# A change to a kernel

A Trainium2 kernel in raw Bass. Each change is traced through the code before it is run; then its result is given, and at the end why.

## The inputs

From the reference program:

~~~python
D_MODEL = 1024
BATCH = 1
SEQ = 256
DEPTH = 1
SB_HEADS = 8
SB_HEAD_DIM = 64
MLA_HEADS = 8
QK_NOPE_DIM = 64
QK_ROPE_DIM = 32
V_HEAD_DIM = 64
Q_LORA_RANK = 256
KV_LORA_RANK = 128
SB_WIDTH = SB_HEADS * SB_HEAD_DIM
MLA_WIDTH = MLA_HEADS * V_HEAD_DIM
D_MIX = SB_WIDTH + MLA_WIDTH
IN_COLS = 3 * SB_WIDTH + Q_LORA_RANK + KV_LORA_RANK + QK_ROPE_DIM
D_FF = 2816
CONV_WIDTH = 3
PLE_DIM = 256
Q_BLOCK = 128
ROPE_THETA = 10000.0
NORM_EPS = 1e-6
MAX_POS_OFFSET = 4096
CHUNK = 64
D_MIX_2 = D_MODEL
C_CONV = D_MIX_2 // 4
CONV_WIDTH_2 = 31
N_HEADS = 8
HEAD_DIM = 64
D_ATT = N_HEADS * HEAD_DIM
D_Q_LAT = 256
D_KV_LAT = 128
IDX_HEADS = 8
IDX_DIM = 64
TOPK_MAX = 256
C_POOL = D_MIX_2 // 4
POOL_WINDOWS = (2, 4, 8, 16)
POOL_GROUP = C_POOL // 4
N_GROUPS = 4
EXPERTS_PER_GROUP = 8
N_EXPERTS = N_GROUPS * EXPERTS_PER_GROUP
D_EXPERT = 512
MOE_BLOCK = 128
EPS = 1e-6
IN_SPLITS = (C_CONV, C_CONV, D_Q_LAT, D_KV_LAT, IDX_HEADS * IDX_DIM, IDX_DIM, IDX_HEADS, C_POOL)
def setup_inputs(seed=0):
    out = dict(first_inputs(seed))
    for name, value in second_inputs(seed + 1).items():
        if name != "x":
            out[name + "_2"] = value
    return out
def setup_inputs(seed=0):
    import zlib
    import numpy as np
    out = dict(_drawn_inputs(seed))
    spreads = {}
    factors = {'conv_b': 6.183,
     'g_ple_gate': 5.526,
     'b_ple_gate': 8.0,
     'norm1_g_2': 8.0,
     'conv_b_2': 52.749,
     'conv_ln_g_2': 8.0,
     'conv_ln_b_2': 50.986,
     'q_norm_g_2': 8.0,
     'kv_norm_g_2': 8.0,
     'w_uq_2': 3.159,
     'w_uk_2': 3.061,
     'pool_scale_2': 5.623,
     'norm2_g_2': 5.33,
     'router_g_b_2': 8.0,
     'router_e_b_2': 8.0}
    for name, (base, spread) in spreads.items():
        noise = np.random.default_rng([zlib.crc32(name.encode()), seed]).standard_normal(out[name].shape)
        drawn = base * np.exp(spread * noise) if base else spread * noise
        out[name] = __import__('jax').numpy.asarray(drawn.astype(out[name].dtype))
    for name, factor in factors.items():
        out[name] = (out[name] * factor).astype(out[name].dtype)
    return out
~~~

## The kernel

This version passes the check below. Parts that the changes do not touch are left out, as marked.

~~~python
import math
import concourse.bass as bass
from concourse import mybir
from contextlib import ExitStack
import numpy as np
F32 = mybir.dt.float32
F32R = mybir.dt.float32r
I32 = mybir.dt.int32
ALU = mybir.AluOpType
ACT = mybir.ActivationFunctionType
AX = mybir.AxisListType
S = 256
NE = 32
RING = 6
SLOT = 4096
# ... lines 16 to 18 left out
OUTSIDE = -3.0e38
# ... lines 20 to 31 left out
CON = {}
NCON = 0
for _n, _c in CONSTS:
    CON[_n] = (NCON, _c)
    NCON += _c
STREAMS = ["win", "wqkv", "wo", "wup", "wdown", "wple", "wgate", "modw", "win2", "wsm2", "wout2", "exps"]
class Queue:
    def __init__(self, sem, serial=False):
        self.sem, self.count, self.items, self.serial = sem, 0, [], serial
# ... lines 41 to 46 stand in the diff
    def dma(self, fn, sem, value, *waits):
        self.items.append((waits, fn, sem, 16))
        return (sem, value)
    def emit(self, eng):
        seen = {}
        def wait(w):
# ... lines 53 to 59 left out
            if v > seen.get(id(sem), 0):
                eng.wait_ge(sem, v)
                seen[id(sem)] = v
        for waits, fn, sem, by in self.items:
            for w in waits:
                wait(w)
            ins = fn(eng)
            if sem is not None:
                ins.then_inc(sem, by)
def build(nc, A, out):
    with ExitStack() as ctx:
        def sb(name, shape, dt=F32):
# ... lines 72 to 75 left out
        xT = sb("xT", [128, 2048])
        with nc.sbuf_tensor("fr_h", [128, 2048], F32R) as fr_h:
            pass
        hT = sb("hT", [128, 2048])
        sq = sb("sq", [128, 2048])
        yT = sb("yT", [128, 2048])
        with nc.sbuf_tensor("fr", [128, 17408], F32R) as fr:
            pass
        ar = sb("ar", [128, 17408])
        cols = sb("cols", [128, NCOLS])
        con = sb("con", [128, NCON])
        flag = sb("flag", [128, 1], I32)
        rb = sb("rb", [128, 2, S])
        sd = sb("sd", [128, 2, S])
        misc = sb("misc", [128, 384])
        ps = ctx.enter_context(nc.psum_tensor("ps", [128, 8, 512], F32))
# ... lines 92 to 96 left out
        def load(name, dst, src, *waits):
            return sp.dma(lambda e: e.dma_start(dst, src), sem(f"s_{name}"), 16, *waits)
        def col(name, k=0, n=1):
            o = COL[name][0] + k
            return cols[:, o:o + n]
# ... lines 102 to 104 left out
        def tile(buf, k, o=0):
            return buf[:, o + k * S:o + (k + 1) * S]
        def bank(b, lo=0, hi=512):
            return ps[:, b, lo:hi]
# ... lines 109 to 111 left out
        class Slot:
            def __init__(self, src, n, extra=None):
                if extra is not None:
                    at, name, waits = extra
                    self.i, self.mem = None, ar[:, at:at + n]
                    self.ready = load(name, self.mem, src, waits)
# ... lines 118 to 124 left out
            def ap(self, lo, n):
                return self.mem[:, lo:lo + n]
            def free(self, token):
                if self.i is not None:
                    freed[self.i] = token
        def stream(name, j, n=SLOT, extra=None):
            return Slot(A[name][j][:, 0:n], n, extra)
        read = [None] * 8
        nextb = [0]
        def take():
            b = nextb[0] % 8
            nextb[0] += 1
            return b
        def mm(o, l, r, start, stop, *waits, inc=0):
            return pe(lambda e: e.matmul(o, l, r, start=start, stop=stop, skip_group_check=True), *waits, inc=inc)
        def chain(o, pairs, *waits, first=True):
            n = len(pairs)
            for k, p in enumerate(pairs):
                t = mm(o, p[0], p[1], first and k == 0, k == n - 1, list(waits) if k == 0 else None,
                       p[2] if len(p) > 2 else None, inc=int(k == n - 1))
            return t
        def a_copy(o, i, *w, scale=1.0):
            return act(lambda e: e.activation(o, i, ACT.Copy, scale=scale), *w)
        def a_fn(o, i, f, *w, **kw):
            return act(lambda e: e.activation(o, i, f, **kw), *w)
        def v_copy(o, i, *w):
            return dve(lambda e: e.tensor_copy(o, i), *w)
        def v_tt(o, a, b, op, *w):
            return dve(lambda e: e.tensor_tensor(o, a, b, op), *w)
        def v_ts(o, a, s1, s2, op0, op1, *w):
            if op1 is None:
                return dve(lambda e: e.tensor_scalar(o, a, s1, None, op0), *w)
            return dve(lambda e: e.tensor_scalar(o, a, s1, s2, op0, op1), *w)
        def v_stt(o, a, s, b, op0, op1, *w):
# ... lines 159 to 177 stand in the diff
            return r, dve(lambda e: e.reciprocal(r, sd[:, which, :]), t)
        def apply_norm(dst, src, gain, nt, r, t_r, *waits, at=0):
            out_t = []
            for k in range(nt):
                out_t.append(v_stt(tile(dst, k, at), tile(src, k), gain(k), r, ALU.mult, ALU.mult, t_r, d_cols, *waits))
            return out_t
        class Norm:
# ... lines 185 to 187 left out
            def square(self, i, src, *waits):
                return a_fn(sq[:, i * 512:(i + 1) * 512], src, ACT.Square, self.t if i == 0 else None, *waits)
            def add(self, i, tok):
                for n in range(2):
                    k = 2 * i + n
                    self.t = mm(bank(self.b, 0, S), ones, tile(sq, k), k == 0, k == 7, tok, read[self.b] if k == 0 else None,
                                d_con, inc=int(n == 1))
            def end(self):
# ... lines 196 to 204 stand in the diff
                read[b] = t
# ... lines 206 to 298 stand in the diff
            v = ap.rearrange("p (h n) -> p h n", n=384)
            ts = []
            for h in range(2):
                x = v[:, h, :].rearrange("p (c t) -> p c t", t=128)[:, 0:3:2, :]
                ts.append(pool(lambda e, x=x: e.affine_select(out=x, in_=x, pattern=[[0, 2], [1, 128]], base=-1,
                               channel_multiplier=-1, compare_op=ALU.is_ge, fill=0.0), *w))
            return ts
        OB = (6, 7)
        def weighted(i, src, v, t_src, t_vv, obank):
            for par in range(2):
                h = 2 * i + par
                o = ps[64 * par:64 * par + 64, obank, (i % 2) * S:(i % 2) * S + S]
                mm(o, ar[:, v + 64 * h:v + 64 * h + 64], src[:, par * 384:par * 384 + 256], True, False,
                   t_src, t_vv, read[obank] if i % 2 == 0 else None)
                t = mm(o[:, 128:256], ar[:, v + 512 + 64 * h:v + 512 + 64 * h + 64], src[:, par * 384 + 256:par * 384 + 384],
                       False, True, inc=1)
            return t
        def two(b):
# ... lines 317 to 332 stand in the diff
            t_a = a_fn(a, a, ACT.Exp, t_a, scale=-1.0)
# ... lines 334 to 347 stand in the diff
            wt = pair(wT, i)
# ... lines 349 to 442 stand in the diff
                t1 = dve(lambda e: e.tensor_reduce(m[:, 0:2], s2[:, :, 0:128], AX.X, ALU.max), t, ptok.get(i - 2))
                t2 = dve(lambda e: e.tensor_reduce(m[:, 2:4], s2[:, :, 128:384], AX.X, ALU.max), t)
                t3 = v_ts(m[:, 4:8], m[:, 0:4], -scale, None, ALU.mult, None, t1, t2)
# ... lines 446 to 453 left out
                for par in range(2):
                    for lo, hi, c in ((0, 128, par), (128, 384, 2 + par)):
                        x = s[:, par * 384 + lo:par * 384 + hi]
# ... lines 457 to 464 stand in the diff
                        o = ps[:, b + par, n * 128:n * 128 + 128]
# ... lines 466 to 483 stand in the diff
                q, k = qm + S * h, km + S * h
                mm(ps[:, b + par, 0:128], ar[0:96, q:q + 128], ar[0:96, k:k + 128], True, True,
                   t_qm, t_km, t_kmr, read[b], read[b + 1])
# ... lines 487 to 514 stand in the diff
                    b = take()
                    chain(bank(b, 0, S), tiles_of(w, 256 * i, src=src, toks=toks), w.ready, read[b])
# ... lines 517 to 534 stand in the diff
            return low(lo, src, hi.bitcast(F32), ALU.subtract, t)
        wp_n, wp_free = [0], [None] * 4
        def weight_parts(src, low, *waits):
# ... lines 538 to 541 left out
            return i, h, l, split(src, h, l, low, wp_free[i], tx if i >= 2 else None, *waits)
# ... lines 543 to 545 left out
        th = apply_norm(hT, xT, lambda k: col("g_pre_ffn", k), 8, r, t_r)
# ... lines 547 to 551 left out
        def activate(j, bs, t):
            bufs = []
# ... lines 554 to 597 left out
        DB = (4, 5, 6, 7)
        nm, sqd = Norm(0, 0), []
        for j in range(6):
            nk = 4 if j < 5 else 2
            w = stream("wdown", j, nk * 1024)
            for k in range(nk):
                f = 4 * j + k
                fh, fl = tile(fr, f, FH), tile(fr, f, FL)
                for m in range(8):
# ... lines 607 to 615 left out
                    if f == 21 and m % 2 == 1:
                        sqd.append(nm.square(m // 2, bank(DB[m // 2]), t))
            w.free(t)
# ... lines 619 to 625 stand in the diff
        w = stream("wple", 0, 2048)
        nextb[0] = 0
        t_e = []
# ... lines 629 to 636 left out
        nm = Norm(0, 5)
        banks, ts, sqd, tts = [], [], None, []
# ... lines 639 to 656 left out
        r, t_r = nm.end()
        nx, t_x = Norm(1, 6), []
# ... lines 659 to 678 left out
        qu, qabs, vd, score, rel = 3904, 4928, 6976, 8000, 8384
        work, madd = 10432, 10816
        pu, p2, p4, p8, p16, pmx = 11200, 11744, 12288, 12832, 13104, 13376
        sA, wT = 13888, 15424
# ... lines 683 to 685 left out
        th = modulated(1, 0, "norm1_g", r_x)
# ... lines 687 to 693 left out
        read[bg] = tg = a_fn(ar[:, ctmp:ctmp + 512], bank(bg), ACT.Sigmoid, t, t_x)
        upad = ar[:, up:up + 572].rearrange("p (c t) -> p c t", t=286)
        read[bv] = t_u = v_tt(upad[:, :, 30:286], bank(bv).rearrange("p (c t) -> p c t", t=S),
                              ar[:, ctmp:ctmp + 512].rearrange("p (c t) -> p c t", t=S), ALU.mult, tg, t, t_z)
# ... lines 698 to 723 left out
        bq, bk = take(), take()
        chain(bank(bq, 0, S), tiles_of(w, 0), w.ready, read[bq])
        t1 = chain(bank(bq, S, 512), tiles_of(w, 128))
# ... lines 727 to 729 left out
        read[bq] = t1 = a_copy(yT[:, 0:512], bank(bq), t1)
        tk = a_copy(yT[:, 512:768], bank(bk, 0, S), t)
        a_copy(ar[0:64, kiz:kiz + S], ps[0:64, bk, S:512], t, t_z2)
        read[bk] = t_ki = a_copy(ar[64:128, kiz + S:kiz + 512], ps[64:128, bk, S:512], t, t_z2)
# ... lines 734 to 736 left out
        chain(bank(b, 0, S), tiles_of(w, 0, ncol=264), w.ready, read[b])
        t = chain(bank(b, S, 512), tiles_of(w, 128, ncol=264))
        puv = ar[:, pu:pu + 544].rearrange("p (c t) -> p c t", t=272)
        read[b] = t_pu = a_copy(puv[:, :, 16:272], bank(b).rearrange("p (c t) -> p c t", t=S), t, t_z3)
# ... lines 741 to 746 left out
        read[b] = t_wi = a_copy(wi, ps[:, b, 0:16], t)
# ... lines 748 to 750 left out
        t2 = p_tt(pview(p2, 2)[:, :, 16:272], puv[:, :, 16:272], puv[:, :, 15:271], ALU.add, t_pu)
# ... lines 752 to 758 left out
        for lo, src, c in ((0, p2, 0), (64, p4, 0), (0, p8, 1), (64, p16, 1)):
# ... lines 760 to 764 left out
        r, t_r = norm_scale(yT[:, 0:512], 2, 256, 0, t1)
        t_cq = apply_norm(ar, yT, lambda k: col("q_norm", k), 2, r, t_r, at=cqn)
        r, t_r = norm_scale(yT[:, 512:768], 1, 128, 1, tk)
        t_ckv = v_stt(ar[:, ckvn:ckvn + S], yT[:, 512:768], col("kv_norm"), r, ALU.mult, ALU.mult, t_r)
        nextb[0] = 0
# ... lines 770 to 813 left out
        nextb[0] = 0
# ... lines 815 to 829 left out
        t_vd = []
# ... lines 831 to 840 left out
        def dsa_scores(i, b):
# ... lines 842 to 847 left out
        def dsa_mask(i, b, s, t, t_free):
# ... lines 849 to 853 left out
        def conv_norm():
            b = 6
            t = chain(bank(b, 0, S), [(ones, tile(ar, k, cacc)) for k in range(2)], tcv, read[b])
            read[b] = t = a_copy(rb[:, 0, :], bank(b, 0, S), t, t_cq, scale=1.0 / 256)
            tds = [v_tt(tile(ar, c, cacc), tile(ar, c, cacc), rb[:, 0, :], ALU.subtract, t) for c in range(2)]
            r, t_r = norm_scale(ar[:, cacc:cacc + 512], 2, 256, 1, tds, t_ckv)
            tds = [v_tt(tile(ar, c, cacc), tile(ar, c, cacc), r, ALU.mult, t_r) for c in range(2)]
# ... lines 861 to 871 stand in the diff
        for c in range(2):
            t_p = a_fn(tile(yT, 6 + c), bank(b, S * c, S * c + S), ACT.Copy, t, scale=col("pool_scale", c))
        read[b] = t_p
        t_arena = [t, t_at, tcv, t_pm]
        conv_norm()
        nextb[0] = 0
        toks = [t_mix[0], t_mix[1], t_at[0], t_at[0], t_at[1], t_at[1], t_p, t_p]
        banks, ts = project("wout2", yT, toks)
        nx, tt = Norm(1, take()), []
# ... lines 881 to 887 left out
        t_x = tt
        th = modulated(4, 3, "norm2_g", r_x)
        b = take()
        for j in range(2):
            t = chain(ps[:, b, 36 * j:36 * j + 36],
                      [(hT[:, k * S + 128 * j:k * S + 128 * j + 128], rw[:, 36 * k:36 * k + 36], th[k]) for k in range(8)], read[b], t_rw)
# ... lines 894 to 900 stand in the diff
            go += 2 * n
            return o
        go = 80
# ... lines 904 to 908 left out
        def softmax_small(x, n, t):
# ... lines 910 to 914 left out
            t1 = dve(lambda e: e.tensor_reduce(s_[:, :, 0], d, AX.X, ALU.add), t)
            t1 = dve(lambda e: e.reciprocal(s_, s_), t1)
            return d, v_tt(d, d, bc(s_, n), ALU.mult, t1)
        def first_max(p, n, t):
            m, t = rmax(p, t)
            k = alloc(n)
            t1 = v_tt(k, p, bc(m, n), ALU.is_equal, t)
# ... lines 922 to 945 left out
        t1 = v_tt(den, m1, m2, ALU.add, t)
        t1 = dve(lambda e: e.reciprocal(den, den), t1)
        t1 = v_tt(den, den, gmax, ALU.mult, t1)
        msk = alloc(8)
        t_msk = v_tt(msk, oh1, oh2, ALU.add, t)
        t2 = v_tt(oh1, oh1, bc(m1, 8), ALU.mult, t, t_msk)
        t3 = v_tt(oh2, oh2, bc(m2, 8), ALU.mult, t, t_msk)
        t2 = v_tt(oh1, oh1, oh2, ALU.add, t2, t3)
        t2 = v_tt(oh1, oh1, bc(den, 8), ALU.mult, t2, t1)
        G = alloc(32)
# ... lines 956 to 987 left out
        for lo, hi in ((0, 4), (4, 32)):
# ... lines 989 to 995 left out
        read[rk] = t
# ... lines 997 to 1081 left out
        tt = add_experts(t)
# ... lines 1083 to 1085 left out
        def overflow(pe, act, dve, sp):
# ... lines 1087 to 1093 left out
            def omm(o, l, r, start, stop, *waits, inc=0):
                return pe(lambda e: e.matmul(o, l, r, start=start, stop=stop, skip_group_check=True), *waits, inc=inc)
# ... lines 1096 to 1169 left out
        nextb[0] = 0
        r, t_r = norm_scale(xT[:, :], 8, 1024, 0, tt)
        tt = apply_norm(yT, xT, lambda k: col("final_g", k), 8, r, t_r)
# ... lines 1173 to 1194 left out
def _rows(w):
    k, n = w.shape
    return w.reshape(k // 128, 128, n).transpose(1, 0, 2)
# ... lines 1198 to 1203 left out
def lay_out(I):
    L = {k: np.asarray(v) for k, v in I.items()}
# ... lines 1206 to 1208 left out
    A = {}
# ... lines 1210 to 1235 left out
        for half in range(2):
# ... lines 1237 to 1241 left out
    }
    A["con"] = np.concatenate([np.asarray(consts[n_], np.float32) for n_, _ in CONSTS], 1)
    w = L["w_in"]
    kr = w[:, 1920:1952]
# ... lines 1246 to 1255 stand in the diff
    w = L["w_up"]
    A["wup"] = _slots([np.concatenate([w[:, 256 * i:256 * i + 256], w[:, 2816 + 256 * i:2816 + 256 * i + 256]], 1) for i in range(11)])
    A["wdown"] = _slots([L["w_down"][512 * i:512 * i + 512] for i in range(6)])
    A["wple"] = _slots([L["w_ple"]])
# ... lines 1260 to 1271 left out
    for g in range(4):
        lo = 64 * (g % 2)
# ... lines 1274 to 1278 left out
    for i, nm in enumerate(("exp_w1_2", "exp_w3_2")):
# ... lines 1280 to 1298 left out
~~~

## The check

Each version is built for the chip and then run in the instruction-level simulator with its race detector on. The run must end, and the outputs must be finite and agree with the reference within bounds. A version can fail by a data race, a semaphore race, a deadlock, NaN or inf, wrong values, a read of memory that it has not written, or a refusal by the build. The simulator fills memory that was never written with NaN and refuses most reads of bytes that still belong to an earlier tile. The race detector takes semaphore waits and drains, with what follows from them, as order. Queue order serves between TensorE's matmuls and transposes, except in the row-tile case below; on another engine it does not order a compute instruction's write after an earlier compute instruction's read, whatever the distance. It also counts as data races, when nothing orders them, two engines on one PSUM bank and 32-partition quadrant, reads included; two matmuls from different row tiles of one tiling mode into one bank and quadrant; and two Pool instructions in which different Q7 cores both read or both write the same 16 partitions, the cores being counted from each operand's start partition. A wait on an engine's compute instruction covers its earlier compute instructions. Most reads of SBUF or PSUM bytes last written under another tensor's name are refused, padding included.

## Change 1, to the kernel above

~~~diff
--- before.py
+++ after.py
@@ -41,6 +41,7 @@
     def __call__(self, fn, *waits, inc=1):
         if self.serial and self.count:
             waits += ((self.sem, self.count),)
+        waits = tuple(list(w) if isinstance(w, list) else w for w in waits)
         self.items.append((waits, fn, self.sem if inc else None, 1))
         self.count += 1 if inc else 0
         return (self.sem, self.count)
@@ -159,19 +160,19 @@
             return dve(lambda e: e.scalar_tensor_tensor(out=o, in0=a, scalar=s, in1=b, op0=op0, op1=op1), *w)
         def p_tt(o, a, b, op, *w):
             return pool(lambda e: e.tensor_tensor(o, a, b, op), *w)
-        d_x = load("x", xT[:, :], A["xT"])
         d_cols = load("cols", cols[:, :], A["cols"])
+        d_x = [load(f"x{i}", xT[:, 1024 * i:1024 * i + 1024], A["xT"][:, 1024 * i:1024 * i + 1024]) for i in range(2)]
+        w_q = stream("win", 0)
         d_con = load("con", con[:, :], A["con"])
-        pos_i = sq[:, 1024:1024 + S].bitcast(I32)
+        pos_i = ar[:, 15360:15360 + S].bitcast(I32)
         d_pos = load("pos", pos_i, A["pos"])
         ident, ntri, ones = cn("ident"), cn("ntri"), cn("ones")
         eps = misc[:, 0:1]
         t_eps = dve(lambda e: e.memset(misc[:, 0:1], EPS))
-        t_half = dve(lambda e: e.memset(misc[:, 1:2], 0.0))
-        def norm_scale(src, nt, dim, which, *waits):
-            t = a_fn(sq[:, 0:nt * S], src, ACT.Square, *waits)
-            b = take()
-            t = chain(bank(b, 0, S), [(ones, tile(sq, k)) for k in range(nt)], t, read[b], d_con)
+        def norm_scale(src, nt, dim, which, *waits, at=0, b=None):
+            t = a_fn(sq[:, at:at + nt * S], src, ACT.Square, *waits)
+            b = take() if b is None else b
+            t = chain(bank(b, 0, S), [(ones, tile(sq, k, at)) for k in range(nt)], t, read[b], d_con)
             r = rb[:, which, :]
             t = a_fn(sd[:, which, :], bank(b, 0, S), ACT.Sqrt, t, t_eps, bias=eps, scale=1.0 / dim)
             read[b] = t
@@ -196,9 +197,9 @@
                 r, d = rb[:, self.which, :], sd[:, self.which, :]
                 read[self.b] = t = a_fn(d, bank(self.b, 0, S), ACT.Sqrt, self.t, t_eps, bias=eps, scale=1.0 / 1024)
                 return r, dve(lambda e: e.reciprocal(r, d), t)
-        def residual(src_banks, gain, r, t_r, nb):
+        def residual(src_banks, gain, r, t_r, nb, fill=()):
             nx = Norm(1, nb)
-            out = []
+            out, sqd = [], []
             for i, b in enumerate(src_banks):
                 for n in range(2):
                     t = v_stt(tile(yT, 2 * i + n), bank(b, n * S, n * S + S), gain(2 * i + n), r, ALU.mult, ALU.mult, t_r, d_cols)
@@ -206,93 +207,100 @@
                 o, y = xT[:, i * 512:(i + 1) * 512], yT[:, i * 512:(i + 1) * 512]
                 t = p_tt(o, o, y, ALU.add, t)
                 out.append(t)
-                nx.add(i, nx.square(i, o, t))
+                sqd.append(nx.square(i, o, t))
+            for j in fill:
+                mod_slot(j)
+            for i in range(4):
+                nx.add(i, sqd[i])
             return out, nx.end()
-        qz, kT, vS = 0, 2048, 3072
-        sA, sB, wT = 4096, 5632, 7168
-        qm, km, vm = 8704, 10752, 12800
-        qn, kvn, cosT, sinT, rt = 13824, 14336, 14592, 14848, 15104
+        qT, kT, vS = 0, 1024, 2048
+        sA, sB, wT = 3072, 4608, 6144
+        qm, km, vm = 7680, 9728, 11776
+        qn, kvn, cosT, sinT, rt = 12800, 13312, 13568, 13824, 14080
+        cond, modp, pA, rxo = 15104, 6144, 16384, 17152
         oT = hT
-        t_qz = pool(lambda e: e.memset(ar[:, qz:qz + 2048], 0.0))
-        R = slice(64, 96)
-        pf, kk, an = ar[R, rt:rt + S], ar[R, rt + S:rt + 2 * S], ar[R, rt + 2 * S:rt + 3 * S]
-        t = v_copy(pf, pos_i[R, :], d_pos)
-        t = v_ts(pf, pf, con[R, CON["freq"][0]:CON["freq"][0] + 1], None, ALU.mult, None, t, d_con)
+        def wide(ap, n):
+            return ap.rearrange("p (o t) -> p o t", o=1).broadcast_to([128, n, ap.shape[1]])
+        def by(ap, n):
+            return ap.rearrange("p (n t) -> p n t", t=n)
+        silu_c = misc[:, 8:16]
+        t_silu = a_fn(silu_c, col("c", 0, 8), ACT.Silu, d_cols)
+        t_cond = []
+        def spread_cond(*waits):
+            c = ar[:, cond:cond + 256]
+            t = pool(lambda e: e.memset(c, 0.0), *waits)
+            t_cond.append(pool(lambda e: e.tensor_copy(by(c, 32)[:, :, 0], silu_c), t, t_silu))
+        cm = yT[:, 1536:1920]
+        t = pool(lambda e: e.memset(cm, 0.0))
+        cmv = by(cm, 128)[:, 0:3:2, :]
+        t_cm = pool(lambda e: e.affine_select(out=cmv, in_=cmv, pattern=[[0, 2], [-1, 128]], base=0,
+                    channel_multiplier=1, compare_op=ALU.is_ge, fill=OUTSIDE), t)
+        th = []
+        for k in range(8):
+            th.append(v_ts(tile(hT, k), tile(xT, k), col("g_pre_mix", k), None, ALU.mult, None, d_x[k // 4], d_cols))
+        tsq = [a_fn(sq[:, 1024 * i:1024 * i + 1024], xT[:, 1024 * i:1024 * i + 1024], ACT.Square, d_x[i]) for i in range(2)]
+        def tiles_of(w, m, nt=8, ncol=512, width=128, src=None, toks=None, at=0):
+            src, toks = (hT, th) if src is None else (src, toks)
+            return [(w.ap(k * ncol + m, width), tile(src, k, at), toks[k]) for k in range(nt)]
+        R, R2, RS = slice(64, 96), slice(64, 128), slice(96, 128)
+        pf, kk, an = ar[R2, rt:rt + S], ar[R2, rt + S:rt + 2 * S], ar[R2, rt + 2 * S:rt + 3 * S]
+        t = v_copy(pf, pos_i[R2, :], d_pos)
+        t = v_ts(pf, pf, con[R2, CON["freq"][0]:CON["freq"][0] + 1], None, ALU.mult, None, t, d_con)
         t_ang = t
         C1, C2 = 6.28125, float(np.float32(round((2 * math.pi - 6.28125) * 2 ** 21) / 2 ** 21))
         C3 = 2 * math.pi - C1 - C2
         MAGIC = 12582912.0
-        t_tab = []
+        t_tab, t_an = [], None
         for name, add, dst in (("sin", 0.0, sinT), ("cos", 0.25, cosT)):
+            o = ar[R2, dst:dst + S]
             t = v_ts(kk, pf, 1.0 / (2 * math.pi), add, ALU.mult, ALU.add, t, t_ang)
             t = v_ts(kk, kk, MAGIC, MAGIC, ALU.add, ALU.subtract, t)
-            t = v_stt(an, kk, -C1, pf, ALU.mult, ALU.add, t)
-            t = v_stt(an, kk, -C2, an, ALU.mult, ALU.add, t)
-            t = v_stt(an, kk, -C3, an, ALU.mult, ALU.add, t)
-            t = v_ts(an, an, add * 2 * math.pi, 3.1415925, ALU.add, ALU.min, t)
-            t = v_ts(an, an, -3.1415925, None, ALU.max, None, t)
-            t = a_fn(ar[R, dst:dst + S], an, ACT.Sin, t)
-            if name == "sin":
-                t = v_ts(ar[R, dst:dst + S], ar[R, dst:dst + S], con[R, CON["sign"][0]:CON["sign"][0] + 1], None,
-                         ALU.mult, None, t)
+            t = v_stt(o, kk, -C1, pf, ALU.mult, ALU.add, t)
+            t = v_stt(o, kk, -C2, o, ALU.mult, ALU.add, t)
+            t = v_stt(o, kk, -C3, o, ALU.mult, ALU.add, t)
+            t = v_ts(o, o, add * 2 * math.pi, 3.1415925, ALU.add, ALU.min, t)
+            t = v_ts(o, o, -3.1415925, None, ALU.max, None, t)
             t_tab.append(t)
-        r, t_r = norm_scale(xT[:, :], 8, 1024, 0, d_x)
-        th = apply_norm(hT, xT, lambda k: col("g_pre_mix", k), 8, r, t_r)
-        def tiles_of(w, m, nt=8, ncol=512, width=128, src=None, toks=None, at=0):
-            src, toks = (hT, th) if src is None else (src, toks)
-            return [(w.ap(k * ncol + m, width), tile(src, k, at), toks[k]) for k in range(nt)]
-        w = stream("win", 0)
+        rx0 = ar[:, rxo:rxo + S]
+        b = 0
+        def x_stats():
+            t = chain(bank(0, 0, S), [(ones, tile(sq, k), tsq[k // 4]) for k in range(8)], d_con)
+            read[0] = t = a_fn(sd[:, 0, :], bank(0, 0, S), ACT.Sqrt, t, t_eps, bias=eps, scale=1.0 / 1024)
+            return dve(lambda e: e.reciprocal(rx0, sd[:, 0, :]), t)
+        chain(bank(4, 0, S), tiles_of(w_q, 0), w_q.ready)
+        t1 = chain(bank(4, S, 512), tiles_of(w_q, 128))
+        t_rx = x_stats()
+        chain(bank(5, 0, S), tiles_of(w_q, 256))
+        t2 = chain(bank(5, S, 512), tiles_of(w_q, 384))
+        w_q.free(t2)
         t_q = []
-        for j in range(2):
-            b = take()
-            chain(bank(b, 0, S), tiles_of(w, 256 * j), w.ready, read[b])
-            t = chain(bank(b, S, 512), tiles_of(w, 256 * j + 128))
-            for lo, hi, par in ((0, 64, 0), (64, 128, 1)):
-                dst = ar[lo:hi, qz:qz + 2048].rearrange("p (m e t) -> p m e t", e=2, t=S)[:, 2 * j:2 * j + 2, par, :]
-                src = ps[lo:hi, b, :].rearrange("p (m t) -> p m t", t=S)
-                t2 = a_copy(dst, src, t, t_qz, scale=0.125)
-            read[b] = t2
-            t_q.append(t2)
-        w.free(t)
+        for j, t in enumerate((t1, t2)):
+            o = ar[:, qT + 512 * j:qT + 512 * j + 512]
+            read[4 + j] = v_stt(by(o, S), by(bank(4 + j), S), 0.125, wide(rx0, 2), ALU.mult, ALU.mult, t, t_rx)
+            t_q.append(read[4 + j])
+        for i, dst in enumerate((sinT, cosT)):
+            o = ar[R2, dst:dst + S]
+            t_tab[i] = a_fn(o, o, ACT.Sin, t_tab[i])
+        o = ar[R2, sinT:sinT + S]
+        t_tab[0] = v_ts(o, o, con[R2, CON["sign"][0]:CON["sign"][0] + 1], None, ALU.mult, None, t_tab[0])
+        spread_cond()
+        def soft_tables():
+            act(lambda e: e.preload_act_table_set("natural_log_exp_and_others"), inc=0)
+        soft_tables()
         w = stream("win", 1)
         t_k = []
         for j in range(2):
-            b = take()
-            chain(bank(b, 0, S), tiles_of(w, 256 * j), w.ready, read[b])
+            b = 6 + j
+            chain(bank(b, 0, S), tiles_of(w, 256 * j), w.ready)
             t = chain(bank(b, S, 512), tiles_of(w, 256 * j + 128))
-            read[b] = v_copy(ar[:, kT + 512 * j:kT + 512 * (j + 1)], bank(b), t)
+            o = ar[:, kT + 512 * j:kT + 512 * (j + 1)]
+            read[b] = v_tt(by(o, S), by(bank(b), S), wide(rx0, 2), ALU.mult, t, t_rx)
             t_k.append(read[b])
         w.free(t)
-        w = stream("win", 2)
-        t_v = []
+        rcol = misc[:, 4:6]
         for j in range(2):
-            b = take()
-            t = chain(bank(b), [(hT[:, k * S + 128 * j:k * S + 128 * (j + 1)], w.ap(k * 512, 512), th[k]) for k in range(8)],
-                      w.ready, read[b])
-            read[b] = v_copy(ar[:, vS + 512 * j:vS + 512 * (j + 1)], bank(b), t)
-            t_v.append(read[b])
-        w.free(t)
-        w = stream("win", 3, 8 * 448)
-        bq, bk = take(), take()
-        chain(bank(bq, 0, S), tiles_of(w, 0, ncol=448), w.ready, read[bq])
-        t1 = chain(bank(bq, S, 512), tiles_of(w, 128, ncol=448))
-        chain(bank(bk, 0, S), tiles_of(w, 256, ncol=448), read[bk])
-        bkr = take()
-        chain(ps[R, bkr, 0:S], tiles_of(w, 384, ncol=448, width=32), read[bkr])
-        t2 = chain(ps[R, bkr, S:512], tiles_of(w, 416, ncol=448, width=32))
-        w.free(t2)
-        lat = yT
-        read[bq] = t1 = v_copy(lat[:, 0:512], bank(bq), t1)
-        read[bk] = tk = v_copy(lat[:, 512:768], bank(bk, 0, S), t2)
-        kr = ar[R, rt:rt + S]
-        kr2 = ar[R, rt + S:rt + 2 * S]
-        ta = v_tt(kr, ps[R, bkr, 0:S], ar[R, cosT:cosT + S], ALU.mult, t2, t_tab)
-        tb = v_tt(kr2, ps[R, bkr, S:512], ar[R, sinT:sinT + S], ALU.mult, t2)
-        read[bkr] = tb
-        t_kr = v_tt(kr, kr, kr2, ALU.add, ta, tb)
-        t_kmr = pool(lambda e: e.tensor_copy(
-            ar[R, km:km + 2048].rearrange("p (h t) -> p h t", t=S),
-            ar[R, rt:rt + S].rearrange("p (o t) -> p o t", o=1).broadcast_to([32, 8, S])), t_kr)
+            t = mm(ps[:, 1, j:j + 1], rx0[:, 128 * j:128 * j + 128], ones[:, 0:1], True, True, t_rx, inc=j)
+        read[1] = t_rc = v_ts(rcol, ps[:, 1, 0:2], 1.0 / 128, None, ALU.mult, None, t)
         def pair(buf, i, n=768):
             return ar[:, buf + (i % 2) * 768:buf + (i % 2) * 768 + n]
         def strict(ap, *w):
@@ -317,16 +325,17 @@
             return ps[:, b:b + 2, 0:384]
         def as2(ap):
             return ap.rearrange("p (h n) -> p h n", n=384)
-        z_done, c_done, w_done, pv_done, exp_done = {}, {}, {}, {}, {}
-        t_ob = []
+        z_done, c_done, w_done, pv_done, t_sps = {}, {}, {}, {}, {}
+        nones = misc[:, 128:256]
+        t_no = dve(lambda e: e.memset(misc[:, 128:256], -1.0))
         def sb_scores(i):
             b = 2 * (i % 2)
             for par in range(2):
-                h = 2 * i + par
-                k0 = kT + S * i
-                mm(ps[:, b + par, 0:256], ar[:, k0:k0 + 128], ar[:, qz + S * h:qz + S * h + S], True, True,
+                rows = slice(64 * par, 64 * par + 64)
+                k0, q0 = kT + S * i, qT + S * i
+                mm(ps[:, b + par, 0:256], ar[rows, k0:k0 + 128], ar[rows, q0:q0 + S], True, True,
                    read[b], read[b + 1], t_q, t_k)
-                t = mm(ps[:, b + par, 256:384], ar[:, k0 + 128:k0 + 256], ar[:, qz + S * h + 128:qz + S * h + S],
+                t = mm(ps[:, b + par, 256:384], ar[rows, k0 + 128:k0 + 256], ar[rows, q0 + 128:q0 + S],
                        False, True, inc=1)
             a, l = pair(sA, i), pair(sB, i)
             t_a = a_fn(as2(a), two(b), ACT.Abs, t, z_done.get(i - 2))
@@ -334,14 +343,14 @@
             t_a = a_fn(l, a, ACT.Ln, t_a, c_done.get(i - 2), bias=1.0)
             z_done[i] = t_a
             t_s = v_stt(as2(l), two(b), 0.0, as2(l), ALU.max, ALU.add, t_a)
-            return strict(l, t_s)
-        def sb_weights(i, t_sp):
+            t_sps[i] = [strict(l, t_s), t_no, d_con]
+        def sb_weights(i):
             b = 2 * (i % 2)
             l = pair(sB, i)
             for par in range(2):
                 o = ps[:, b + par, :]
                 x = l[:, par * 384:par * 384 + 384]
-                mm(o[:, 0:256], ntri, x[:, 0:256], False, False, t_sp)
+                mm(o[:, 0:256], ntri, x[:, 0:256], False, False, t_sps[i])
                 mm(o[:, 256:384], ntri, x[:, 256:384], False, False)
                 t = mm(o[:, 128:256], nones, x[:, 256:384], False, True, inc=1)
             c_done[i] = t
@@ -349,94 +358,127 @@
             t = a_fn(as2(wt), two(b), ACT.Exp, t, pv_done.get(i - 2))
             read[b] = read[b + 1] = t
             w_done[i] = strict(wt, t)
-        cond, modp = 16384, 16640
-        t_c0 = pool(lambda e: e.memset(ar[:, cond:cond + 256], 0.0))
-        t_c1 = a_fn(ar[:, cond:cond + 256].rearrange("p (k n) -> p k n", n=32)[:, :, 0], col("c", 0, 8), ACT.Silu, t_c0, d_cols)
+        def sb_values(i):
+            pv_done[i] = weighted(i, pair(wT, i), vS, w_done[i], t_v, OB[i // 2])
         mod = misc[:, 256:304]
-        t_mod = []
+        t_mod, part_of = [], {}
         def mod_slot(j):
             w = stream("modw", j)
-            b, mb = 4, 5
+            b = 4
             for k in range(8):
                 q = 32 * (k % 4)
                 t = mm(ps[q:q + 32, b, :], ar[:, cond + 32 * k:cond + 32 * k + 32], w.ap(k * 512, 512), k < 4, k >= 4,
-                       w.ready, t_c1, read[b], inc=int(k == 7))
+                       w.ready, t_cond[-1], read[b], inc=int(k == 7))
             w.free(t)
-            p = ar[:, modp:modp + 512]
-            read[b] = t = v_copy(p, bank(b), t, t_mod[-2] if len(t_mod) > 1 else None)
+            p = ar[:, modp + 512 * (j % 2):modp + 512 * (j % 2) + 512]
+            read[b] = t = v_copy(p, bank(b), t, part_of.get(j - 2))
+            part_of[j] = t
+            if j:
+                mod_sum(j - 1)
+        def mod_sum(j):
+            p, mb = ar[:, modp + 512 * (j % 2):modp + 512 * (j % 2) + 512], 5
             for i in range(4):
                 t = mm(ps[:, mb, i:i + 1], p[:, 128 * i:128 * i + 128], ones[:, 0:1], True, True,
-                       t, read[mb], inc=int(i == 3))
-            t_mod.append(t)
+                       part_of[j], read[mb], inc=int(i == 3))
+            part_of[j] = t
             read[mb] = t = v_tt(mod[:, 4 * j:4 * j + 4], ps[:, mb, 0:4], col("mod_b", 4 * j, 4), ALU.add, t, d_cols)
             t_mod.append(t)
-        nones = misc[:, 128:256]
-        t_no = dve(lambda e: e.memset(misc[:, 128:256], -1.0))
-        t_sps = {}
-        for i in range(6):
-            if i < 4:
-                t_sps[i] = sb_scores(i)
-            mod_slot(2 * i)
-            if 1 <= i < 5:
-                sb_weights(i - 1, [t_sps[i - 1], t_no, d_con])
-            mod_slot(2 * i + 1)
-            if i >= 2:
-                j = i - 2
-                pv_done[j] = weighted(j, pair(wT, j), vS, w_done[j], t_v, OB[j // 2])
-        t_osb = []
+        sb_scores(0)
+        sb_scores(1)
+        w = stream("win", 3, 8 * 448)
+        bq, bk, bkr = 4, 5, 6
+        chain(bank(bq, 0, S), tiles_of(w, 0, ncol=448), w.ready, read[bq])
+        t1 = chain(bank(bq, S, 512), tiles_of(w, 128, ncol=448))
+        chain(bank(bk, 0, S), tiles_of(w, 256, ncol=448), read[bk])
+        t2 = chain(ps[R2, bkr, 0:S], tiles_of(w, 384, ncol=448, width=64), read[bkr])
+        w.free(t2)
+        lat = yT
+        read[bq] = t1 = v_tt(by(lat[:, 0:512], S), by(bank(bq), S), wide(rx0, 2), ALU.mult, t1, t_rx)
+        read[bk] = tk = v_tt(lat[:, 512:768], bank(bk, 0, S), rx0, ALU.mult, t2)
+        kr = ar[R, rt:rt + S]
+        kr2 = ar[R, rt + S:rt + 2 * S]
+        ta = v_tt(kr, ps[R, bkr, 0:S], ar[R, cosT:cosT + S], ALU.mult, t2, t_tab)
+        tb = v_tt(kr2, ps[RS, bkr, 0:S], ar[RS, sinT:sinT + S], ALU.mult, t2)
+        read[bkr] = tb
+        t_kr = v_tt(kr, kr, kr2, ALU.add, ta, tb)
+        t_kr = v_tt(kr, kr, rx0[R, :], ALU.mult, t_kr)
+        t_kmr = pool(lambda e: e.tensor_copy(
+            ar[R, km:km + 2048].rearrange("p (h t) -> p h t", t=S),
+            ar[R, rt:rt + S].rearrange("p (o t) -> p o t", o=1).broadcast_to([32, 8, S])), t_kr)
+        sb_weights(0)
+        sb_weights(1)
+        w = stream("win", 2)
+        t_v = []
         for j in range(2):
-            read[OB[j]] = a_copy(oT[:, 512 * j:512 * j + 512], bank(OB[j]), pv_done[2 * j + 1])
-            t_osb.append(read[OB[j]])
-        nextb[0] = 0
-        r, t_r = norm_scale(lat[:, 0:512], 2, 256, 0, t1, t_osb)
+            b = 7 - j
+            t = chain(bank(b), [(hT[:, k * S + 128 * j:k * S + 128 * (j + 1)], w.ap(k * 512, 512), th[k]) for k in range(8)],
+                      w.ready, read[b])
+            read[b] = a_copy(ar[:, vS + 512 * j:vS + 512 * (j + 1)], bank(b), t, t_rc, scale=rcol[:, j:j + 1])
+            t_v.append(read[b])
+        w.free(t)
+        r, t_r = norm_scale(lat[:, 0:512], 2, 256, 0, t1, b=4)
+        r2, t_r2 = norm_scale(lat[:, 512:768], 1, 128, 1, tk, b=5, at=1024)
         t_qn = apply_norm(ar, lat, lambda k: col("g_q_lat", k), 2, r, t_r, at=qn)
-        r, t_r = norm_scale(lat[:, 512:768], 1, 128, 1, tk)
-        t_kvn = v_stt(ar[:, kvn:kvn + S], lat[:, 512:768], col("g_kv_lat"), r, ALU.mult, ALU.mult, t_r)
+        t_kvn = v_stt(ar[:, kvn:kvn + S], lat[:, 512:768], col("g_kv_lat"), r2, ALU.mult, ALU.mult, t_r2)
+        soft_tables()
+        sb_scores(2)
+        sb_scores(3)
+        sb_values(0)
+        sb_values(1)
         w = stream("wqkv", 0, 3072)
-        SWP, KVU = 768, 2048
-        t_qm, t_km = [], []
+        KVU = 2048
+        t_qm, t_km, t_osb = [], [], []
+        t_x2 = None
         for i in range(4):
-            b, b2 = take(), take()
+            b = 4 + i % 2
             for par in range(2):
                 h = 2 * i + par
-                chain(ps[0:96, b, par * S:par * S + S],
-                      [(w.ap(k * 1024 + 96 * h, 96), tile(ar, k, qn), t_qn[k]) for k in range(2)], w.ready, read[b])
-                t = chain(ps[R, b2, par * S:par * S + S],
-                          [(w.ap(k * 1024 + SWP + 32 * h, 32), tile(ar, k, qn)) for k in range(2)], read[b2])
+                t = chain(bank(b, par * S, par * S + S),
+                          [(w.ap(k * 1024 + 128 * h, 128), tile(ar, k, qn), t_qn[k]) for k in range(2)], w.ready, read[b])
             q2 = ar[:, qm + 512 * i:qm + 512 * i + 512]
             tq1 = a_copy(q2[0:64, :], ps[0:64, b, :], t)
             x1 = q2[R, :].rearrange("p (h t) -> p h t", t=S)
             o = rt + 2 * S
             x2 = ar[R, o:o + 512].rearrange("p (h t) -> p h t", t=S)
             cb = ar[R, cosT:cosT + S].rearrange("p (o t) -> p o t", o=1).broadcast_to([32, 2, S])
-            sb_ = ar[R, sinT:sinT + S].rearrange("p (o t) -> p o t", o=1).broadcast_to([32, 2, S])
-            ta = v_tt(x1, ps[R, b, :].rearrange("p (h t) -> p h t", t=S), cb, ALU.mult, t, tq1, t_tab)
-            tb = v_tt(x2, ps[R, b2, :].rearrange("p (h t) -> p h t", t=S), sb_, ALU.mult, t,
-                      t_qm[-1] if t_qm else t_kr)
-            read[b], read[b2] = ta, tb
-            t_qm.append(v_tt(x1, x1, x2, ALU.add, ta, tb))
+            sb_ = ar[RS, sinT:sinT + S].rearrange("p (o t) -> p o t", o=1).broadcast_to([32, 2, S])
+            ta = v_tt(x1, ps[R, b, :].rearrange("p (h t) -> p h t", t=S), cb, ALU.mult, t, t_tab)
+            tb = v_tt(x2, ps[RS, b, :].rearrange("p (h t) -> p h t", t=S), sb_, ALU.mult, t, t_x2)
+            read[b] = [tq1, ta, tb]
+            t_x2 = v_tt(x1, x1, x2, ALU.add, ta, tb)
+            t_qm += [tq1, t_x2]
+            if i == 0:
+                read[OB[0]] = a_copy(oT[:, 0:512], bank(OB[0]), pv_done[1])
+                t_osb.append(read[OB[0]])
+            if i == 1:
+                sb_weights(2)
+                sb_weights(3)
         for i in range(4):
-            b = take()
+            b = 4 + i % 2
+            t = chain(bank(b, 0, S), [(w.ap(KVU + 128 * i, 128), ar[:, kvn:kvn + S], t_kvn)], read[b])
             for par in range(2):
-                h = 2 * i + par
-                t = chain(ps[0:64, b, par * S:par * S + S], [(w.ap(KVU + 64 * h, 64), ar[:, kvn:kvn + S], t_kvn)], read[b])
-            read[b] = a_copy(ar[0:64, km + 512 * i:km + 512 * i + 512], ps[0:64, b, :], t)
+                o = ar[0:64, km + 512 * i + S * par:km + 512 * i + S * par + S]
+                read[b] = a_copy(o, ps[64 * par:64 * par + 64, b, 0:S], t)
             t_km.append(read[b])
         t_vm = []
         for j in range(2):
-            b = take()
+            b = 4 + j
             t = chain(bank(b), [(ar[:, kvn + 128 * j:kvn + 128 * j + 128], w.ap(KVU + 512, 512))], read[b])
             read[b] = v_copy(ar[:, vm + 512 * j:vm + 512 * j + 512], bank(b), t)
             t_vm.append(read[b])
         w.free(t)
-        def softmax_heads(score_pair, mask_pair, scale, v, t_vv, bufs, small):
+        sb_values(2)
+        sb_values(3)
+        read[OB[1]] = a_copy(oT[:, 512:1024], bank(OB[1]), pv_done[3])
+        t_osb.append(read[OB[1]])
+        def softmax_heads(score_pair, mask_pair, scale, v, t_vv, bufs, small, fill=None):
             sbuf, pbuf = bufs
             turned, done = {}, {}
             ptok = {}
             def part1(i):
                 b = 2 * (i % 2)
                 t = score_pair(i, b)
-                s = pair(sbuf, i)
+                s = sbuf[i % 2]
                 t = mask_pair(i, b, s, t, turned.get(i - 2))
                 m = small[:, (i % 2) * 16:(i % 2) * 16 + 16]
                 s2 = as2(s)
@@ -457,8 +499,8 @@
                         tn.append(v_ts(x, x, m[:, 12 + c:13 + c], None, ALU.mult, None, t4))
                 ptok[i] = tn
             def part2(i):
-                b = 4
-                s = pair(sbuf, i)
+                b = 2 * (i % 2)
+                s = sbuf[i % 2]
                 for par in range(2):
                     for n, lo in ((0, 0), (1, 128), (2, 256)):
                         x = s[:, par * 384 + lo:par * 384 + lo + 128]
@@ -466,18 +508,20 @@
                         t = pe(lambda e, x=x, o=o: e.transpose(o, x, ident), ptok[i], read[b], read[b + 1],
                                inc=int(par == 1 and n == 2))
                 turned[i] = t
-                p = pair(pbuf, i)
+                p = pbuf[i % 2]
                 read[b] = read[b + 1] = a_copy(as2(p), two(b), t, done.get(i - 2))
-                return read[b]
-            for i in range(6):
-                if i < 4:
-                    part1(i)
-                if 1 <= i < 5:
-                    turned[10 + i - 1] = part2(i - 1)
-                if i >= 2:
-                    j = i - 2
-                    done[j] = weighted(j, pair(pbuf, j), v, turned[10 + j], t_vv, OB[j // 2])
-            return done
+                turned[10 + i] = read[b]
+            def part3(i):
+                done[i] = weighted(i, pbuf[i % 2], v, turned[10 + i], t_vv, OB[i // 2])
+            for step, i in ((1, 0), (1, 1), (0, 0), (2, 0), (0, 1), (1, 2), (3, 0), (0, 2), (2, 1), (0, 3), (1, 3), (3, 1),
+                            (0, 4), (2, 2), (0, 5), (3, 2), (2, 3), (0, 6), (3, 3)):
+                if step:
+                    (part1, part2, part3)[step - 1](i)
+                elif fill:
+                    fill(i)
+                if (step, i) == (3, 1):
+                    yield done[1]
+            yield done[3]
         def mla_scores(i, b):
             for par in range(2):
                 h = 2 * i + par
@@ -487,28 +531,28 @@
                 t = mm(ps[:, b + par, 128:384], ar[0:96, q + 128:q + 256], ar[0:96, k:k + 256], True, True, inc=1)
             return t
         def mla_mask(i, b, s, t, t_free):
-            t = a_copy(as2(s), two(b), t, t_free)
+            t = v_tt(as2(s), two(b), wide(cm, 2), ALU.add, t, t_free, t_cm)
             read[b] = read[b + 1] = t
-            ts = []
-            for par in range(2):
-                x = s[:, par * 384:par * 384 + 384].rearrange("p (c t) -> p c t", t=128)[:, 0:3:2, :]
-                ts.append(pool(lambda e, x=x: e.affine_select(out=x, in_=x, pattern=[[0, 2], [-1, 128]], base=0,
-                               channel_multiplier=1, compare_op=ALU.is_ge, fill=OUTSIDE), t))
-            return ts
+            return t
         small = misc[:, 16:48]
-        done = softmax_heads(mla_scores, mla_mask, 96 ** -0.5, vm, t_vm, (sA, wT), small)
+        tg = []
+        def sb_group():
+            r, t_r = norm_scale(oT[:, 0:1024], 4, 512, 0, t_osb, b=5)
+            soft_tables()
+            tg.extend(apply_norm(hT, hT, lambda k: col("g_grp", k), 4, r, t_r))
+        def mla_fill(i):
+            if i == 1:
+                sb_group()
+            elif i < 6:
+                mod_slot(i - (i > 1))
         t_om = []
-        for j in range(2):
-            read[OB[j]] = a_copy(oT[:, 1024 + 512 * j:1024 + 512 * j + 512], bank(OB[j]), done[2 * j + 1])
-            t_om.append(read[OB[j]])
-        nextb[0] = 0
-        r, t_r = norm_scale(oT[:, 0:1024], 4, 512, 0, t_osb)
-        tg = apply_norm(hT, hT, lambda k: col("g_grp", k), 4, r, t_r)
-        r, t_r = norm_scale(oT[:, 1024:2048], 4, 512, 1, t_om)
-        for k in range(4, 8):
-            tg.append(v_stt(tile(hT, k), tile(hT, k), col("g_grp", k), r, ALU.mult, ALU.mult, t_r))
-        def project(name, src, toks, norm=None):
-            banks, ts, sqd = [], [], None
+        for j, t in enumerate(softmax_heads(mla_scores, mla_mask, 96 ** -0.5, vm, t_vm,
+                              ((yT[:, 0:768], yT[:, 768:1536]), (ar[:, pA:pA + 768], sq[:, 1280:2048])), small, mla_fill)):
+            o = oT[:, 1024 + 512 * j:1536 + 512 * j]
+            read[OB[j]] = a_copy(o, bank(OB[j]), t)
+            t_om.append(a_fn(sq[:, 512 * j:512 * j + 512], o, ACT.Square, read[OB[j]], tg))
+        def project(name, src, toks):
+            banks, ts = [], []
             for j in range(2):
                 w = stream(name, j)
                 for i in range(2):
@@ -517,18 +561,37 @@
                     t = chain(bank(b, S, 512), tiles_of(w, 256 * i + 128, src=src, toks=toks))
                     banks.append(b)
                     ts.append(t)
-                    if norm is not None:
-                        if sqd is not None:
-                            norm.add(2 * j + i - 1, sqd)
-                        sqd = norm.square(2 * j + i, bank(b), t)
                 w.free(t)
-            if norm is not None:
-                norm.add(3, sqd)
             return banks, ts
+        w_o = [stream("wo", j) for j in range(2)]
         nm = Norm(0, 7)
-        banks, ts = project("wo", hT, tg, nm)
+        def wo_half(half, tok, i):
+            w = w_o[i // 2]
+            for n in range(2):
+                for k in range(4 * half, 4 * half + 4):
+                    t = mm(bank(i, n * S, n * S + S), w.ap(k * 512 + 256 * (i % 2) + 128 * n, 128), tile(hT, k),
+                           k == 0 and n == 0, k == 7, w.ready, tok[k], read[i], inc=int(n == 1 and k == 4 * half + 3))
+            return t
+        for i in range(4):
+            wo_half(0, tg, i)
+            if i == 0:
+                t = chain(bank(5, 0, S), [(ones, tile(sq, k), t_om[k // 2]) for k in range(4)], read[5])
+                read[5] = t = a_fn(sd[:, 1, :], bank(5, 0, S), ACT.Sqrt, t, t_eps, bias=eps, scale=1.0 / 512)
+                r = rb[:, 1, :]
+                t_r = dve(lambda e, r=r: e.reciprocal(r, sd[:, 1, :]), t)
+                for k in range(4, 8):
+                    tg.append(v_stt(tile(hT, k), tile(hT, k), col("g_grp", k), r, ALU.mult, ALU.mult, t_r, t_om))
+        banks, sqd = (0, 1, 2, 3), None
+        for i in range(4):
+            t = wo_half(1, tg, i)
+            w_o[i // 2].free(t)
+            if sqd is not None:
+                nm.add(i - 1, sqd)
+            sqd = nm.square(i, bank(i), t, tg)
+        nm.add(3, sqd)
         r, t_r = nm.end()
-        t_x, (r, t_r) = residual(banks, lambda k: col("g_post_mix", k), r, t_r, 6)
+        nextb[0] = 0
+        t_x, (r, t_r) = residual(banks, lambda k: col("g_post_mix", k), r, t_r, 6, fill=(5, 6, 7))
         XH, XL, FH, FL, WP = 0, 2048, 4096, 9728, 15360
         def split(src, hi, lo, low, *waits):
             t = a_copy(hi, src, *waits)
@@ -619,7 +682,9 @@
         for i in range(4):
             nm.add(i, sqd[i])
         r, t_r = nm.end()
-        t_x, (r, t_r) = residual(DB, lambda k: col("g_post_ffn", k), r, t_r, 1)
+        spread_cond(t)
+        t_x, (r, t_r) = residual(DB, lambda k: col("g_post_ffn", k), r, t_r, 1, fill=(8, 9, 10, 11))
+        mod_sum(11)
         th = apply_norm(hT, xT, lambda k: col("g_ple_gate", k), 8, r, t_r)
         pT, eT = 0, 512
         d_p = sp.dma(lambda e: e.dma_start(ar[:, pT:pT + 512], A["pT"]), sem("s_p"), 16, t)
@@ -861,11 +926,12 @@
             for c in range(2):
                 t_mix.append(a_fn(tile(yT, c), tile(ar, c, cacc), ACT.Silu, tds[c], t_cq, t_ckv,
                                   scale=col("ln_g", c), bias=col("ln_b", c)))
-        done = softmax_heads(dsa_scores, dsa_mask, 0.125, vd, t_vd, (sA, wT), small)
         t_at = []
-        for j in range(2):
-            read[OB[j]] = a_copy(yT[:, 512 + 512 * j:1024 + 512 * j], bank(OB[j]), done[2 * j + 1])
+        for j, t in enumerate(softmax_heads(dsa_scores, dsa_mask, 0.125, vd, t_vd,
+                              [[pair(o, i) for i in range(2)] for o in (sA, wT)], small)):
+            read[OB[j]] = a_copy(yT[:, 512 + 512 * j:1024 + 512 * j], bank(OB[j]), t)
             t_at.append(read[OB[j]])
+        t_att = t
         b = take()
         for c in range(2):
             t = chain(bank(b, S * c, S * c + S), [(pw[:, 128 * c:128 * c + 128], tile(ar, c, pmx), t_pm)], t_rw, read[b])
@@ -894,7 +960,7 @@
         go = 0
         lg = ar[:, go:go + 72].rearrange("p (j n) -> p j n", n=36)
         rbias = col("router_b", 0, 36).rearrange("p (o n) -> p o n", o=1).broadcast_to([128, 2, 36])
-        read[b] = t = v_tt(lg, ps[:, b, 0:72].rearrange("p (j n) -> p j n", n=36), rbias, ALU.add, t, done[3], tt)
+        read[b] = t = v_tt(lg, ps[:, b, 0:72].rearrange("p (j n) -> p j n", n=36), rbias, ALU.add, t, t_att, tt)
         def alloc(n):
             nonlocal go
             o = ar[:, go:go + 2 * n].rearrange("p (j n) -> p j n", n=n)
@@ -1246,10 +1312,10 @@
     A["win"] = _slots([w[:, 0:512], w[:, 512:1024], w[:, 1024:1536],
                        np.concatenate([w[:, 1536:1952], kr[:, 16:32], kr[:, 0:16]], 1)])
     q = L["w_q_up"].reshape(256, 8, 96)
-    sw = np.concatenate([q[:, :, 80:96], q[:, :, 64:80]], 2).reshape(256, 256)
+    heads = np.concatenate([q, q[:, :, 80:96], q[:, :, 64:80]], 2).reshape(256, 1024)
     kv = L["w_kv_up"].reshape(128, 8, 128)
     qkv = np.zeros((1, 128, SLOT), np.float32)
-    qkv[0, :, 0:2048] = _rows(np.concatenate([L["w_q_up"], sw], 1)).reshape(128, -1)
+    qkv[0, :, 0:2048] = _rows(heads).reshape(128, -1)
     qkv[0, :, 2048:3072] = np.concatenate([kv[:, :, 0:64].reshape(128, 512), kv[:, :, 64:128].reshape(128, 512)], 1)
     A["wqkv"] = qkv
     A["wo"] = _slots([L["w_o"][:, 0:512], L["w_o"][:, 512:1024]])
~~~

### Trace

1. Hunks in order.
 - `Queue.__call__`: snapshots list waits.
 - Loads: `x` in two halves, `w_q` before `con`; `pos_i` moves from `sq` to `ar[15360:15616]`; `norm_scale` gains `at`, `b`.
 - `residual`: a `fill` list runs `mod_slot(j)` between the squares and `nx.add`.
 - Arena: offsets move; new `cond` 15104, `modp` 6144, `pA` 16384, `rxo` 17152; `cm` at `yT[1536:1920]`.
 - Projections: unnormalised x goes through matmuls and `rx0` scales afterwards; q is kept at 64 rows per head; V moves after win 3.
 - `sb_scores`: 64-row operands. `mod_slot` is split into `mod_slot` and `mod_sum`, summing one call late.
 - MLA: heads are 128 columns wide, with rope halves at `R` and `RS`.
 - `softmax_heads`: a generator with `fill`; `wo_half` splits the output projection in two passes.
 - After the FFN: `spread_cond(t)`, `fill=(8, 9, 10, 11)`, `mod_sum(11)`.
 - DSA calls and `lay_out`: adapted to these.

2. The arena. `qT` 0–1024, `kT` 1024–2048, `vS` 2048–3072, `sA` 3072–4608, `sB` 4608–6144, `wT` 6144–7680, `qm` 7680–9728, `km` 9728–11776, `vm` 11776–12800, `qn` 12800–13312, `kvn` 13312–13568, tables 13568–14080, `rt` 14080–15104, `cond` 15104–15360, `pos_i` 15360–15616, `pA` 16384–17152, `rx0` 17152–17408. The last item ends exactly at the 17408 of `ar`. Only `modp` 6144–7168 lies over another item, `wT`.

3. Does `modp` overwrite `wT` while it is read? `mod_slot(0)` first runs in `mla_fill(0)`, after `sb_values(3)` is queued on PE. Its `v_copy(p, bank(b), t, ...)` waits on a matmul that follows those readers on PE, and MATMULs complete in program order, as the Trainium skill states for TensorE. That wait covers the `wT` reads.

4. `sb_scores` with `rows = slice(64 * par, ...)`: are two row tiles in one bank? par 0 writes bank `b` from row 0; par 1 writes bank `b + 1` from row 64. Banks differ, so no conflict. The second matmul has start False onto columns 256:384, whose bits the first matmul cleared across the bank; it overwrites there. This is sound.

5. Rope operands. `tb = v_tt(x2, ps[RS, b, :]..., sb_, ...)` reads PSUM and SBUF, both from partition 96, and writes partition 64. There is one PSUM input, which is legal on VectorE. `sinT` is now computed on `R2` = 64–127, so rows 96–127 are written before the read. `heads` per head is 96 + 32 = 128 columns, matching `w.ap(k * 1024 + 128 * h, 128)`; 2 × 1024 columns end at `KVU` 2048.

6. Bank release. `read[b] = [tq1, ta, tb]` is nested inside `chain`'s `list(waits)`; lines 53 to 59 of `wait` are left out, so its treatment of nesting is not printed. With V at banks 7 and 6, `weighted` for OB 6 waits `read[6]`, and `t_v` is passed whole.

7. `sq` sharing in MLA. `pbuf[1]` is `sq[1280:2048]`; `sb_group` squares into 0:1024 and `t_om` into 0:512 and 512:1024, waiting on `tg`. The squares are disjoint from `pbuf[1]`, and the `tg` wait follows the matmuls that read the first squares. The `lat` normaliser uses 0:512 and 1024:1280. It closes by address and by the waits.

8. The `mod_slot` schedule by hand. `mla_fill` runs i = 0, 2, 3, 4, 5 as slots 0, 1, 2, 3, 4. `mod_slot(j)` ends with `if j: mod_sum(j - 1)`. So slot 0 sums nothing, slot 1 sums 0, and slot 4 sums 3. Part 4 stays in `ar[6144:6656]` until slot 5, in the first `residual`. Between them come the rest of MLA, `wo_half` and the first loop of the first `residual`, whose printed writes go to `yT`, `xT`, `sq`, `hT`, PSUM and small buffers. Part 4 survives.

9. First residual: `fill=(5, 6, 7)`. Slot 5 sums 4, slot 6 sums 5, slot 7 sums 6. Slot 7 copies its part to `modp + 512 * (7 % 2)`, which is `ar[6656:7168]`. Nothing printed sums 7 here. Only `mod_slot(8)` does, in the second `residual`, after the whole FFN. Who writes 6656–7168 meanwhile?

10. The FFN layout is `XH, XL, FH, FL, WP = 0, 2048, 4096, 9728, 15360`, in `fr`. `fr` is allocated and released at once by `with nc.sbuf_tensor("fr", ...): pass`, then `ar` of the same size is allocated; the code uses both as views of one region. `fh, fl = tile(fr, f, FH), tile(fr, f, FL)` has f from 0 to 21. f = 10 covers 4096 + 2560 = 6656 to 6912, and f = 11 covers 6912 to 7168. Those two tiles are exactly the bytes of part 7. The down projection reads them from `fr`, so they must be written under `fr` earlier in the FFN. The writing lines in 554–597 are left out, but these reads require them.

11. Can a hidden line call `mod_sum(7)` before the FFN? `mod_sum` is created by this change, so every call to it is in the diff. There are two: inside `mod_slot`, and `mod_sum(11)` after the second residual. The latter handles the same delayed tail for slot 11; slot 7 has no such call.

12. Then `mod_slot(8)`: it writes `ar[6144:6656]` (8 % 2 = 0) and calls `mod_sum(7)`, whose matmuls take `p[:, 128 * i:128 * i + 128]` from `ar[6656:7168]`. Those bytes were last written as `fr`. The check refuses most reads of bytes last written under another tensor's name. Were it allowed, mod columns 28–31 would be FFN activations, hence wrong values.

13. Is a race reported instead? Part 7's `v_copy` is on DVE before the residual's `reciprocal` and the following `apply_norm`; FFN work waits on those tokens, which cover the earlier copy. The down projection on PE waits for the `fh` tiles before its matmuls, and `mod_sum(7)` runs later on PE. Writer and reader are ordered, so this is a stale read and not a race.

14. Is `cond` also lost? FL's tile 21 covers 15104–15360, exactly `cond`. `spread_cond(t)` rewrites it under `ar` after the down projection, and slots 8–11 wait `t_cond[-1]`. That place closes, which leaves only the part of slot 7 unrestored.

15. Weighing: the read in `mod_sum(7)` follows on every schedule from printed addresses. The nested wait list is unprinted and not counted. The new accesses traced above closed before it in program order. The forecast is a refused read of bytes that belong to the FFN's `fr`, met when `mod_slot(8)` runs its delayed sum.

Verdict before the run: it reads memory that it has not written, or goes out of bounds (chance of passing: 4 in 100).

### Result

The version read memory that it had not written, or went out of bounds.

~~~text
RuntimeError: Attempt to read data for sbuf tensor ar (id: 13) accessed memory that's potentially conflicting with
  - fr (line 83, 
~~~

## Trying a fix

Steps 9 to 12 found this. The message's `ar` (id 13) is read through part 7, `ar[6656:7168]`; its `fr` (line 83) owns those bytes through tiles 10 and 11. `mod_sum(7)` must run before the FFN, and `mod_slot(8)` must skip it.

~~~diff
--- before.py
+++ after.py
@@ -374,5 +374,5 @@
             read[b] = t = v_copy(p, bank(b), t, part_of.get(j - 2))
             part_of[j] = t
-            if j:
+            if j % 8:
                 mod_sum(j - 1)
         def mod_sum(j):
@@ -593,4 +593,5 @@
         nextb[0] = 0
         t_x, (r, t_r) = residual(banks, lambda k: col("g_post_mix", k), r, t_r, 6, fill=(5, 6, 7))
+        mod_sum(7)
         XH, XL, FH, FL, WP = 0, 2048, 4096, 9728, 15360
         def split(src, hi, lo, low, *waits):
~~~

Part 7 is now summed while it still belongs to `ar`. Slots 0 and 8 sum nothing, so all twelve sums still run once and in order; slot 9 finds the token of sum 7. The new matmuls precede the FFN's on PE, so its later writes of tiles 10 and 11 likely wait past them, and bank 5 is guarded by `read[5]`. The remaining risk is a second fault in later, unprinted lines, which the stop hid. Chance of passing: 82 in 100.

The patched version passed the check.

The patched version passed, which confirms the cause; it was not run on a chip. It cures the fault: part 7 is summed before the FFN takes its bytes, and each part is summed once. The late call for slot 7 is given up; the other delayed sums and all the fills stay. That the FFN's writes wait past sum 7 rested on left-out lines; the race detector reported nothing there. The two edits were tested only together.

## Why change 1 failed

The deciding rule is the check's refusal of a read of bytes last written under another tensor's name. The original kernel was protected because each `mod_slot` summed its own part before it returned, and all twelve calls stood before the FFN, so no part was pending when the region changed names. By the code, a chip would put sums of FFN values into `mod` columns 28 to 31 (not run), so it too would be harmed.

The trace in hindsight. The forecast of the trace was right. Steps 8 to 12 decided it and hold: step 9 by asking who sums slot 7, step 10 by laying the FFN tiles over its bytes. Step 10 inferred the `fr` writes from their readers, since the writing lines are left out, and the message agrees. Step 6 left the nested `read[b]` list open; the patched version keeps that list and passes, which settles it for the check. The second fault that the try allowed for did not appear.

To carry over. When a change delays a consumer by one call of a helper, find the last call before each gap and check that its pending buffer survives until the next call, in particular where another tensor name covers the same bytes.
